# A change to a kernel

A Trainium2 kernel in Tile. Each change is traced through the code before it is run; then its result is given, and at the end why.

## The reference

~~~python
import math
import jax, jax.numpy as jnp
from jax import lax
import numpy as np
D_MODEL = 1024
BATCH = 1
SEQ = 1024
DEPTH = 2
N_META = 16
N_MIXERS = 2
N_ATTN_LAYERS = (DEPTH + 1) // 2
N_GLA_LAYERS = DEPTH // 2
DA_HEADS = 8
DA_HEAD_DIM = D_MODEL // DA_HEADS // 2
DA_V_DIM = 2 * DA_HEAD_DIM
Q_BLOCK = 128
GLA_HEADS = 4
GLA_KEY_DIM = D_MODEL // 2
GLA_VAL_DIM = D_MODEL
GLA_HK = GLA_KEY_DIM // GLA_HEADS
GLA_HV = GLA_VAL_DIM // GLA_HEADS
GLA_GATE_RANK = 16
GLA_GATE_NORM = 16.0
GLA_CHUNK = 64
GLA_IN_DIM = 2 * GLA_KEY_DIM + 2 * GLA_VAL_DIM + GLA_GATE_RANK
D_FF = 4 * D_MODEL
EPS = 1e-6
kernel_name = "hybrid_diffattn_gla_sqrelu"
def rmsnorm(x, w):
    xf = x.astype(jnp.float32)
    y = xf * lax.rsqrt(jnp.mean(xf * xf, axis=-1, keepdims=True) + EPS)
    return (y * w.astype(jnp.float32)).astype(x.dtype)
def lambda_init_for(layer_idx):
    return 0.8 - 0.6 * math.exp(-0.3 * layer_idx)
def alibi_slopes(n_heads):
    return 2.0 ** (-8.0 * jnp.arange(1, n_heads + 1, dtype=jnp.float32) / n_heads)
def diff_attention(x, w_in, lam_params, subln_w, w_out, lambda_init):
    B, L, _ = x.shape
    q, k, v = jnp.split(x @ w_in, [D_MODEL, 2 * D_MODEL], axis=-1)
    q = q.reshape(B, L, DA_HEADS, 2, DA_HEAD_DIM)
    k = k.reshape(B, L, DA_HEADS, 2, DA_HEAD_DIM)
    v = v.reshape(B, L, DA_HEADS, DA_V_DIM)
    lp = lam_params.astype(jnp.float32)
    lam = jnp.exp(jnp.sum(lp[0] * lp[1])) - jnp.exp(jnp.sum(lp[2] * lp[3])) + lambda_init
    slopes = alibi_slopes(DA_HEADS)[None, :, None, None, None]
    scale = DA_HEAD_DIM ** -0.5
    bounds = [(0, N_META)] + [(s, min(s + Q_BLOCK, L)) for s in range(N_META, L, Q_BLOCK)]
    outs = []
    for s, e in bounds:
        qb = q[:, s:e]
        kb = k[:, :e]
        vb = v[:, :e]
        scores = jnp.einsum('bqhcd,bkhcd->bhcqk', qb, kb).astype(jnp.float32) * scale
        dist = (jnp.arange(s, e)[:, None] - jnp.arange(e)[None, :]).astype(jnp.float32)
        scores = jnp.where(dist >= 0.0, scores - slopes * dist, -jnp.inf)
        p = jax.nn.softmax(scores, axis=-1)
        attn = p[:, :, 0] - lam * p[:, :, 1]
        outs.append(jnp.einsum('bhqk,bkhe->bqhe', attn.astype(vb.dtype), vb))
    o = jnp.concatenate(outs, axis=1)
    o = rmsnorm(o, subln_w) * (1.0 - lambda_init)
    return o.reshape(B, L, DA_HEADS * DA_V_DIM) @ w_out
def gla_chunk(S, q, k, v, glog):
    C = q.shape[2]
    b = jnp.cumsum(glog, axis=2)
    causal = jnp.tril(jnp.ones((C, C), dtype=bool))
    diff = b[:, :, :, None, :] - b[:, :, None, :, :]
    decay = jnp.exp(jnp.where(causal[:, :, None], diff, -jnp.inf))
    a = jnp.einsum('bhid,bhjd,bhijd->bhij', q, k, decay)
    o = jnp.einsum('bhij,bhje->bhie', a, v) + jnp.einsum('bhid,bhde->bhie', q * jnp.exp(b), S)
    b_last = b[:, :, -1:, :]
    S = jnp.exp(b_last[:, :, 0, :, None]) * S + jnp.einsum('bhjd,bhje->bhde', k * jnp.exp(b_last - b), v)
    return S, o
def gla(x, w_in, w_gate_up, gate_bias, norm_w, w_out):
    B, L, _ = x.shape
    splits = [GLA_KEY_DIM, 2 * GLA_KEY_DIM, 2 * GLA_KEY_DIM + GLA_VAL_DIM, 2 * GLA_KEY_DIM + 2 * GLA_VAL_DIM]
    q, k, v, g, gz = jnp.split(x @ w_in, splits, axis=-1)
    glog = jax.nn.log_sigmoid((gz @ w_gate_up + gate_bias).astype(jnp.float32)) / GLA_GATE_NORM
    def heads(t, d):
        return t.reshape(B, L, GLA_HEADS, d).transpose(0, 2, 1, 3).astype(jnp.float32)
    q = heads(q, GLA_HK) * (GLA_HK ** -0.5)
    k = heads(k, GLA_HK)
    v = heads(v, GLA_HV)
    glog = heads(glog, GLA_HK)
    S0 = jnp.zeros((B, GLA_HEADS, GLA_HK, GLA_HV), jnp.float32)
    S, o_meta = gla_chunk(S0, q[:, :, :N_META], k[:, :, :N_META], v[:, :, :N_META], glog[:, :, :N_META])
    n_real = L - N_META
    n_chunks = n_real // GLA_CHUNK
    def to_chunks(t):
        t = t[:, :, N_META:]
        return t.reshape(B, GLA_HEADS, n_chunks, GLA_CHUNK, t.shape[-1]).transpose(2, 0, 1, 3, 4)
    def step(state, inp):
        return gla_chunk(state, *inp)
    _, o_real = lax.scan(step, S, (to_chunks(q), to_chunks(k), to_chunks(v), to_chunks(glog)))
    o_real = o_real.transpose(1, 2, 0, 3, 4).reshape(B, GLA_HEADS, n_real, GLA_HV)
    o = jnp.concatenate([o_meta, o_real], axis=2).transpose(0, 2, 1, 3)
    o = rmsnorm(o, norm_w) * jax.nn.silu(g.reshape(B, L, GLA_HEADS, GLA_HV).astype(jnp.float32))
    return o.reshape(B, L, GLA_VAL_DIM).astype(x.dtype) @ w_out
def sq_relu_mlp(x, w_up, w_down):
    return jnp.square(jax.nn.relu(x @ w_up)) @ w_down
def setup_inputs(seed: int = 0) -> dict:
    key = jax.random.key(seed)
    ks = jax.random.split(key, 17)
    def nrm(k, shape, scale):
        return jax.random.normal(k, shape, jnp.float32) * scale
    return {
        "x": nrm(ks[0], (BATCH, SEQ, D_MODEL), 1.0),
        "meta_tokens": nrm(ks[1], (N_META, D_MODEL), 1.0),
        "mix_norm_w": 1.0 + nrm(ks[2], (DEPTH, D_MODEL), 0.02),
        "attn_w_in": nrm(ks[3], (N_ATTN_LAYERS, D_MODEL, 3 * D_MODEL), D_MODEL ** -0.5),
        "attn_lambda": nrm(ks[4], (N_ATTN_LAYERS, 4, DA_HEAD_DIM), 0.1),
        "attn_subln_w": 1.0 + nrm(ks[5], (N_ATTN_LAYERS, DA_V_DIM), 0.02),
        "attn_w_out": nrm(ks[6], (N_ATTN_LAYERS, DA_HEADS * DA_V_DIM, D_MODEL), (DA_HEADS * DA_V_DIM) ** -0.5),
        "gla_w_in": nrm(ks[7], (N_GLA_LAYERS, D_MODEL, GLA_IN_DIM), D_MODEL ** -0.5),
        "gla_w_gate_up": nrm(ks[8], (N_GLA_LAYERS, GLA_GATE_RANK, GLA_KEY_DIM), GLA_GATE_RANK ** -0.5),
        "gla_gate_bias": nrm(ks[9], (N_GLA_LAYERS, GLA_KEY_DIM), 0.02),
        "gla_norm_w": 1.0 + nrm(ks[10], (N_GLA_LAYERS, GLA_HV), 0.02),
        "gla_w_out": nrm(ks[11], (N_GLA_LAYERS, GLA_VAL_DIM, D_MODEL), GLA_VAL_DIM ** -0.5),
        "mlp_norm_w": 1.0 + nrm(ks[12], (DEPTH, D_MODEL), 0.02),
        "mlp_w_up": nrm(ks[13], (DEPTH, D_MODEL, D_FF), D_MODEL ** -0.5),
        "mlp_w_down": nrm(ks[14], (DEPTH, D_FF, D_MODEL), D_FF ** -0.5),
        "final_norm_w": 1.0 + nrm(ks[15], (D_MODEL,), 0.02),
    }
def reference(x, meta_tokens, mix_norm_w, attn_w_in, attn_lambda, attn_subln_w, attn_w_out,
              gla_w_in, gla_w_gate_up, gla_gate_bias, gla_norm_w, gla_w_out,
              mlp_norm_w, mlp_w_up, mlp_w_down, final_norm_w):
    B = x.shape[0]
    meta = jnp.broadcast_to(meta_tokens[None].astype(x.dtype), (B, N_META, D_MODEL))
    h = jnp.concatenate([meta, x], axis=1)
    for i in range(DEPTH):
        hn = rmsnorm(h, mix_norm_w[i])
        j = i // N_MIXERS
        if i % N_MIXERS == 0:
            h = h + diff_attention(hn, attn_w_in[j], attn_lambda[j], attn_subln_w[j], attn_w_out[j],
                                   lambda_init_for(i))
        else:
            h = h + gla(hn, gla_w_in[j], gla_w_gate_up[j], gla_gate_bias[j], gla_norm_w[j], gla_w_out[j])
        h = h + sq_relu_mlp(rmsnorm(h, mlp_norm_w[i]), mlp_w_up[i], mlp_w_down[i])
    return rmsnorm(h[:, N_META:], final_norm_w)
_drawn_inputs = setup_inputs
def setup_inputs(seed=0):
    import zlib
    import numpy as np
    out = dict(_drawn_inputs(seed))
    spreads = {}
    factors = {'attn_lambda': 4.83,
     'attn_subln_w': 2.917,
     'gla_gate_bias': 8.0,
     'gla_norm_w': 25.826,
     'final_norm_w': 8.161,
     'mlp_norm_w': 3.04}
    for name, (base, spread) in spreads.items():
        noise = np.random.default_rng([zlib.crc32(name.encode()), seed]).standard_normal(out[name].shape)
        drawn = base * np.exp(spread * noise) if base else spread * noise
        out[name] = __import__('jax').numpy.asarray(drawn.astype(out[name].dtype))
    for name, factor in factors.items():
        out[name] = (out[name] * factor).astype(out[name].dtype)
    return out
~~~

## The kernel

This version passes the check below. Parts that the changes do not touch are left out, as marked.

~~~python
import math
from contextlib import ExitStack
import concourse.bass as bass
import concourse.tile as tile
from concourse import mybir
from concourse._compat import with_exitstack
F32 = mybir.dt.float32
F32R = mybir.dt.float32r
I32 = mybir.dt.int32
U8 = mybir.dt.uint8
AF = mybir.ActivationFunctionType
ALU = mybir.AluOpType
AX = mybir.AxisListType
P = 128
D = 1024
KT = D // P
NMETA = 16
SEQ = 1024
L = SEQ + NMETA
NH = 8
GH = 4
EPS = 1e-6
LAM0 = 0.2
LEVELS = (64, 32, 16, 8, 4, 2, 1)
CH3 = ((0, 348), (348, 346), (694, 346))
CH2 = ((16, 512), (528, 512))
SP_MIXW, SP_MLPW, SP_FINW, SP_SUBW, SP_GB, SP_GNW, SP_N = 0, 16, 32, 40, 41, 45, 47
def col_chunks(n):
    if n <= 512:
        return [(0, n)]
    if n <= 1024:
        return [(0, n // 2), (n // 2, n // 2)]
    return list(CH3)
XB = tuple(range(22, 32)) + tuple(range(34, 40))
HB = (32, 33, 16, 17, 18, 19, 20, 21)
NP = 3
PAIRS = ((0, 3), (1, 4), (2, 5), (6, 7))
KPERM = (0, 1, 2, 6, 3, 4, 5, 7)
CT = ((0, 512), (512, 512))
CTAIL = ((0, 512), (512, 256), (768, 256))
@with_exitstack
def tile_hybrid_trunk(ctx, tc, hT, win, lamp, wout, gwin, gwz, gwup, gwout, wup, wdn,
                      small, ident_d, ones_d, dist_d, masks_d, out):
    nc = tc.nc
    uid = [0]
    def nm(s):
        uid[0] += 1
        return f"{s}_{uid[0]}"
    cpool = ctx.enter_context(tc.tile_pool(name="cpool", bufs=1))
    spool = ctx.enter_context(tc.tile_pool(name="spool", bufs=1))
    wpool = ctx.enter_context(tc.tile_pool(name="wpool", bufs=2))
    tpool = ctx.enter_context(tc.tile_pool(name="tpool", bufs=4))
    mpool = ctx.enter_context(tc.tile_pool(name="mpool", bufs=2))
    dpool = ctx.enter_context(tc.tile_pool(name="dpool", bufs=1, space=bass.MemoryType.DRAM))
    ppool = ctx.enter_context(tc.tile_pool(name="ppool", bufs=1, space=bass.MemoryType.PSUM))
    def slot(i, name, dt=F32, shape=(P, L)):
        return spool.tile(list(shape), dt, tag=f"s{i}", name=nm(name))
    BANKS = {"pj": 2, "s": 3, "tp": 2, "o": 1}
    def psum(tag):
        return ppool.tile([P, 512], F32, tag=tag, name=nm("ps"), bufs=BANKS[tag])
    cyc = [0]
    ALLB = ["pj", "pj", "s", "s", "s", "tp", "tp", "o"]
    def bank_any():
        t = ALLB[cyc[0] % 8]
        cyc[0] += 1
        return psum(t)
    def bank_pj():
        return psum("pj")
    def tmp(name):
        return tpool.tile([P, 520], F32, tag="tmp", name=nm(name))
    ident = cpool.tile([P, P], F32, name="ident")
    ones = cpool.tile([P, P], F32, name="ones")
    sm = cpool.tile([P, SP_N], F32, name="sm")
    nsd = cpool.tile([P, L], F32, tag="dist", name="nsd")
    one_b = cpool.tile([P, 1], F32, name="one_b")
# ... lines 76 to 83 left out
    def mlp_units(i):
        u = [(("up", i, p), None) for p in range(16)]
        return u + [(wdn[i, b, m], W7) for b in range(4) for m in range(KT)]
    units += mlp_units(0)
    for hd in range(GH):
        units += [(gwin[hd], W7)]
        if hd == 0:
            units += [(gwz, P)]
        units += [(gwin[4 + hd], W7)]
        units += [(gwin[8 + 2 * hd + e], W7) for e in range(2)]
        units += [(gwin[16 + 2 * hd + e], W7) for e in range(2)]
    units += [(gwout[m][:, :6 * P], 6 * P) for m in range(NP)]
    units += [(gwout[0:NP, :, 6 * P:].rearrange("m p c -> p m c"), NP * 2 * P)]
# ... lines 97 to 100 left out
    def w_dma(n):
        if n < len(units) and n not in raws:
# ... lines 103 to 107 left out
            raw = wpool.tile([P, KT * P], F32, tag="raw", name=nm("raw"))
            dst = raw[:, :w]
            if len(src.shape) == 3:
                dst = dst.rearrange("p (m c) -> p m c", m=src.shape[1])
            nc.sync.dma_start(dst, src)
            raws[n] = raw
    def w_split(n, alloc=None):
# ... lines 115 to 121 left out
        if alloc is None:
            wh = wpool.tile([P, KT * P], F32R, tag="wh", name=nm("wh"))
# ... lines 124 to 131 left out
            wl = wpool.tile([P, KT * P], F32R, tag="wl", name=nm("wl"))
# ... lines 133 to 137 left out
    def w_use(ahead=True):
        n = used[0]
        used[0] += 1
        w_split(n)
        if ahead:
            w_dma(n + 1)
            w_split(n + 1)
            w_dma(n + 2)
        return split[n]
    def mm3(ps, w, wc, xs, c0, n, k0=0, k1=None):
        wh, wl = w
        k1 = len(xs) if k1 is None else k1
        for j in range(k0, k1):
            xh, xl = xs[j]
            w0 = wc[j]
            nc.tensor.matmul(ps[:, :n], wh[:, w0:w0 + P], xh[:, c0:c0 + n], start=j == 0, stop=False)
            nc.tensor.matmul(ps[:, :n], wl[:, w0:w0 + P], xh[:, c0:c0 + n], start=False, stop=False)
            nc.tensor.matmul(ps[:, :n], wh[:, w0:w0 + P], xl[:, c0:c0 + n], start=False,
                             stop=j == len(xs) - 1)
    KCOLS = [k * P for k in range(KT)]
    def proj(xs, chunks, evict, bank, done=None, ahead=True):
        w = w_use(ahead)
        for c0, n in chunks:
            ps = bank()
            mm3(ps, w, KCOLS, xs, c0, n)
            evict(ps, c0, n)
            if c0 + n == L and done is not None:
                done()
            yield
    def proj_k(get_x, chunks, evicts, bank):
        w = [w_use() for _ in evicts]
        pss = [[bank() for _ in chunks] for _ in evicts]
        for k in range(KT):
            x = get_x(k)
            for u in range(len(evicts)):
                for (c0, n), ps in zip(chunks, pss[u]):
                    for pi, (wi, xi) in enumerate(((0, 0), (1, 0), (0, 1))):
                        nc.tensor.matmul(ps[:, :n], w[u][wi][:, k * P:(k + 1) * P], x[xi][:, c0:c0 + n],
                                         start=k == 0 and pi == 0, stop=k == KT - 1 and pi == 2)
        for u, ev in enumerate(evicts):
            for (c0, n), ps in zip(chunks, pss[u]):
                ev(ps, c0, n)
    def split_to(hi, lo, src):
        nc.scalar.copy(hi, src)
        nc.vector.tensor_sub(lo, src, hi.bitcast(F32))
    def drain(g):
        for _ in g:
            pass
    def make_x(h, wcol, sh, sl, s=slice(0, L)):
        xh = slot(sh, "xh", F32R)
        xl = slot(sl, "xl", F32R)
        w = sm[:, wcol:wcol + 1]
        nc.scalar.activation(xh[:, s], h[:, s], AF.Copy, scale=w)
        nc.vector.scalar_tensor_tensor(xl[:, s], h[:, s], w, xh[:, s].bitcast(F32), ALU.mult, ALU.subtract)
        return xh, xl
    def new_acc():
        return cpool.tile([P, L], F32, tag="rs", name=nm("rs"))
    def feed(acc, first, h, chunks):
        for c0, n in chunks:
            if first:
                nc.scalar.activation(acc[:, c0:c0 + n], h[:, c0:c0 + n], AF.Square)
            else:
                q = tmp("sq")
                nc.scalar.activation(q[:, :n], h[:, c0:c0 + n], AF.Square)
                nc.vector.tensor_add(acc[:, c0:c0 + n], acc[:, c0:c0 + n], q[:, :n])
    def finish_rs(acc, chunks, bank, square=False):
        for c0, n in chunks:
            ps = bank()
            nc.tensor.matmul(ps[:, :n], ones, acc[:, c0:c0 + n], start=True, stop=True)
            v = tmp("v")
            nc.vector.tensor_scalar(v[:, :n], ps[:, :n], 1.0 / D, EPS, ALU.mult, ALU.add)
            r = tmp("r")
            nc.scalar.activation(r[:, :n], v[:, :n], AF.Ln)
            nc.scalar.activation(r[:, :n], r[:, :n], AF.Exp, scale=-0.5)
# ... lines 212 to 217 left out
    def small_rs(ssq, add, cnt, lo, hi):
        w = mpool.tile([P, 16], F32, tag="nrm_w", name=nm("nw"))
        r = mpool.tile([P, 16], F32, tag="nrm_r", name=nm("nr"))
        t = mpool.tile([P, 16], F32, tag="nrm_t", name=nm("nt"))
        sl = slice(lo, hi)
        if add is None:
            nc.vector.tensor_scalar(w[:, sl], ssq[:, sl], 1.0 / cnt, EPS, ALU.mult, ALU.add)
        else:
            nc.vector.tensor_mul(t[:, sl], add[:, sl], add[:, sl])
            nc.vector.tensor_scalar(w[:, sl], ssq[:, sl], 1.0 / cnt, None, ALU.mult)
            nc.vector.scalar_tensor_tensor(w[:, sl], t[:, sl], EPS, w[:, sl], ALU.mult, ALU.add)
        nc.scalar.activation(t[:, sl], w[:, sl], AF.Ln)
        nc.scalar.activation(r[:, sl], t[:, sl], AF.Exp, scale=-0.5)
        nc.vector.tensor_mul(t[:, sl], r[:, sl], r[:, sl])
        nc.vector.tensor_mul(t[:, sl], t[:, sl], w[:, sl])
        nc.vector.tensor_scalar(t[:, sl], t[:, sl], -0.5, 1.5, ALU.mult, ALU.add)
        nc.vector.tensor_mul(r[:, sl], r[:, sl], t[:, sl])
        return r
    hs = [slot(34 + m if m < 6 else m - 6 + 30, "h") for m in range(KT)]
    early = []
    for n in range(2):
        raws[n] = wpool.tile([P, KT * P], F32, tag="raw", name=nm("raw"))
        early.append((wpool.tile([P, KT * P], F32R, tag="wh", name=nm("wh")),
                      wpool.tile([P, KT * P], F32R, tag="wl", name=nm("wl"))))
        split[n] = early[n]
    def early_dma(n, a, b):
        nc.sync.dma_start(raws[n][:, a:b], units[n][0][:, a:b])
    def early_split(n, a, b):
        wh, wl = early[n]
        nc.scalar.copy(wh[:, a:b], raws[n][:, a:b])
        nc.vector.tensor_sub(wl[:, a:b], raws[n][:, a:b], wh[:, a:b].bitcast(F32))
    def load_h0(m):
        nc.sync.dma_start(hs[m], hT[m * P:(m + 1) * P, :])
# ... lines 251 to 263 left out
    for m in range(KT):
# ... lines 265 to 267 left out
            early_split(1, 0, 256)
        elif m == 2:
            early_split(0, 256, W7)
            early_split(1, 256, W7)
        xs.append(make_x(hs[m], SP_MIXW + m, 2 * m, 2 * m + 1))
    acc = rs = new_acc()
    osp = [dpool.tile([P, 2, L], F32, tag=f"osp{h}", name=f"osp{h}") for h in range(NH)]
    LO, HI = slice(0, 64), slice(64, 128)
    subw = cpool.tile([P, 1], F32, name="subw")
    nlam = cpool.tile([P, 1], F32, name="nlam")
    def ev_scaled(dst, f):
        def ev(ps, c0, n):
            nc.vector.scalar_tensor_tensor(dst[:, c0:c0 + n], ps[:, :n], f, rs[:, c0:c0 + n], ALU.mult, ALU.mult)
        return ev
    def ev_rs(dst):
        def ev(ps, c0, n):
            nc.vector.tensor_mul(dst[:, c0:c0 + n], ps[:, :n], rs[:, c0:c0 + n])
        return ev
    def split_q(h, q):
        b = 16 + 8 * (h % 2)
        Q = [slot(b + c, "Q", F32R) for c in range(2)]
        nc.scalar.copy(Q[0][LO], q[LO])
        nc.scalar.copy(Q[1][HI], q[HI])
        nc.vector.tensor_sub(Q[0][HI], q[LO], Q[0][LO].bitcast(F32))
        nc.vector.tensor_sub(Q[1][LO], q[HI], Q[1][HI].bitcast(F32))
        return Q
    def split_k(h, k):
        b = 16 + 8 * (h % 2)
        KH = [slot(b + 2 + c, "KH", F32R) for c in range(2)]
        KL = [slot(b + 4 + c, "KL", F32R) for c in range(2)]
        for c, (a, o) in enumerate(((LO, HI), (HI, LO))):
            nc.scalar.copy(KH[c][a], k[a])
            nc.vector.tensor_sub(KL[c][a], k[a], KH[c][a].bitcast(F32))
            nc.sync.dma_start(KH[c].bitcast(F32)[o], KH[c].bitcast(F32)[a])
            nc.sync.dma_start(KL[c].bitcast(F32)[o], KL[c].bitcast(F32)[a])
        return KH, KL
    def turn_v(h, v):
        V = slot(16 + 8 * (h % 2) + 6, "V", F32, (P, 8, P))
        Vm = mpool.tile([NMETA, P], F32, tag="vm", name=nm("vm"))
        for g in range(2):
            tp = psum("tp")
            for j in range(4):
                kb = 4 * g + j
                nc.tensor.transpose(tp[:, j * P:(j + 1) * P], v[:, NMETA + kb * P:NMETA + (kb + 1) * P], ident)
            nc.scalar.copy(V[:, 4 * g:4 * g + 4, :].rearrange("p a b -> p (a b)"), tp)
        tp = psum("tp")
        nc.tensor.transpose(tp[:NMETA, :P], v[:, 0:NMETA], ident)
        nc.scalar.copy(Vm, tp[:NMETA, :P])
        return V, Vm
    def att_project(h, R):
        q = slot(32, "qst")
        yield from proj(xs, CH3, ev_scaled(q, 0.125), bank_pj, lambda: R.update(Q=split_q(h, q)))
        k = slot(33, "kst")
        yield from proj(xs, CH3, ev_rs(k), bank_pj, lambda: R.update(K=split_k(h, k)))
        v = slot(32, "vst")
        yield from proj(xs, CH3, ev_rs(v), bank_pj, lambda: R.update(V=turn_v(h, v)))
    def spill(dst, t, c0, n):
        hi = tpool.tile([P, 520], F32R, tag="tmp", name=nm("sh"))[:, :n]
        lo = tpool.tile([P, 520], F32R, tag="tmp", name=nm("sl"))[:, :n]
        split_to(hi, lo, t[:, :n])
        nc.sync.dma_start(dst[:, 0, c0:c0 + n], hi.bitcast(F32))
        nc.sync.dma_start(dst[:, 1, c0:c0 + n], lo.bitcast(F32))
    class Head:
        def __init__(self, h, R):
            self.h, self.R = h, R
            self.sums = mpool.tile([P, 2, 9], F32, tag="sums", name=nm("sums"))
            self.ssq = mpool.tile([P, 9], F32, tag="ssq", name=nm("ssq"))
            self.e, self.pt, self.osb = {}, {}, {}
        def score(self, i):
            if i == 0 and self.h > 0:
                nc.scalar.mul(nsd, nsd, 0.5)
            Q, (KH, KL), sums = self.R["Q"], self.R["K"], self.sums
            nk = NMETA + P * i
            off = 912 if i == 0 else 1024 - P * i
            q0 = 0 if i == 0 else NMETA + P * (i - 1)
            e = [slot(34 + 2 * (i % 3) + c, "e") for c in range(2)]
            st4 = mpool.tile([P, 16], F32, tag="mx", name=nm("mx"))
            mx = st4[:, 0:8].rearrange("p (c j) -> p c j", j=4)
            nmx, rho = st4[:, 8:10], st4[:, 10:12]
            chs = col_chunks(nk)
            for c in range(2):
                for j, (c0, n) in enumerate(chs):
                    ps = psum("s")
                    w = n
                    nc.tensor.matmul(ps[:, :w], Q[c][:, q0:q0 + P], KH[c][:, c0:c0 + w], start=True, stop=False)
                    nc.tensor.matmul(ps[:, :w], Q[c][:, q0:q0 + P], KL[c][:, c0:c0 + w], start=False, stop=True)
                    last = j == len(chs) - 1
                    nc.vector.tensor_tensor_reduce(
                        e[c][:, c0:c0 + n], ps[:, :n], nsd[:, off + c0:off + c0 + n], 1.0,
                        -3.0e38 if j == 0 else mx[:, c, j - 1:j], ALU.add, ALU.max,
                        mx[:, c, 3:4] if last else mx[:, c, j:j + 1])
                nc.vector.tensor_scalar(nmx[:, c:c + 1], mx[:, c, 3:4], -1.0, None, ALU.mult)
                nc.scalar.activation(e[c][:, :nk], e[c][:, :nk], AF.Exp, bias=nmx[:, c:c + 1],
                                     accum_out=sums[:, c, i:i + 1])
            nc.vector.reciprocal(rho[:, 0:1], sums[:, 1, i:i + 1])
            nc.vector.scalar_tensor_tensor(rho[:, 1:2], sums[:, 0, i:i + 1], nlam, rho[:, 0:1], ALU.mult, ALU.mult)
            nc.vector.scalar_tensor_tensor(e[0][:, :nk], e[1][:, :nk], rho[:, 1:2], e[0][:, :nk],
                                           ALU.mult, ALU.add)
            self.e[i] = e[0]
        def turn(self, i):
            a = self.e.pop(i)
            blocks = [(NMETA + P * b, b) for b in range(i)] + [(0, -1)]
            res = []
            for g in range(0, len(blocks), 4):
                part = blocks[g:g + 4]
                tp = psum("tp")
                pt = tmp("pt")
                w = P * len(part)
                if i == 0:
                    nc.tensor.transpose(tp[:NMETA, :P], a[:, 0:NMETA], ident)
                    nc.scalar.copy(pt[:NMETA, :P], tp[:NMETA, :P])
                else:
                    for j, (c0, b) in enumerate(part):
                        nc.tensor.transpose(tp[:, j * P:(j + 1) * P], a[:, c0:c0 + P], ident)
                    nc.scalar.copy(pt[:, :w], tp[:, :w])
                res += [(pt, j, b) for j, (_, b) in enumerate(part)]
            self.pt[i] = res
        def av(self, i):
            V, Vm = self.R["V"]
            res = self.pt.pop(i)
            o = psum("o")
            n = len(res)
            for d, (pt, j, b) in enumerate(res):
                s = slice(j * P, (j + 1) * P)
                if b < 0:
                    nc.tensor.matmul(o[:, :P], pt[:NMETA, s], Vm, start=d == 0, stop=d == n - 1)
                else:
                    nc.tensor.matmul(o[:, :P], pt[:, s], V[:, b, :], start=d == 0, stop=d == n - 1)
            g, lo = (0, 0) if i < 4 else (1, 4)
            if g not in self.osb:
                self.osb[g] = slot((23, 31)[g], "osb", F32, (P, 5, P))
            nc.vector.tensor_copy(self.osb[g][:, i - lo, :], o[:, :P])
            nc.scalar.activation(o[:, :P], o[:, :P], AF.Square, accum_out=self.ssq[:, i:i + 1])
            if i == 3:
                self.norm(0, 4)
            elif i == 8:
                self.norm(4, 9)
        def norm(self, lo, hi):
            r = small_rs(self.ssq, self.sums[:, 0, :], P, lo, hi)
            ob = self.osb[lo // 4]
            for j in range(hi - lo):
                nc.vector.tensor_scalar(ob[:, j, :], ob[:, j, :], r[:, lo + j:lo + j + 1], None, ALU.mult)
            idx = list(range(lo, hi))
            while idx:
                part, idx = idx[:4], idx[4:]
                tp = psum("tp")
                w = 0
                for i in part:
                    m = NMETA if i == 0 else P
                    nc.tensor.transpose(tp[:, w:w + m], ob[:m, i - lo, :], ident[:m, :m])
                    w += m
                t0 = 0 if part[0] == 0 else NMETA + P * (part[0] - 1)
                ot = tmp("ot")
                nc.scalar.activation(ot[:, :w], tp[:, :w], AF.Copy, scale=subw)
                if self.h == NH - 1:
                    if lo == 0:
                        op0.new_o(7)
                    op0.put_o(7, ot, t0, w)
                else:
                    spill(osp[self.h], ot, t0, w)
    q0t, k0t = slot(32, "qst"), slot(33, "kst")
    R0 = {}
    def first_ev(ev):
        return lambda ps, c0, n: late.append((ev, ps, c0, n))
    late = []
    for m in range(KT):
        if m == 0:
            nc.scalar.activation(acc, hs[m], AF.Square)
        else:
            sq = slot(16 + m, "sq")
            nc.scalar.activation(sq, hs[m], AF.Square)
            nc.vector.tensor_add(acc, acc, sq)
    finish_rs(acc, CH3, lambda: psum("o"))
    proj_k(lambda k: xs[k], CH3, [first_ev(ev_scaled(q0t, 0.125)), first_ev(ev_rs(k0t))], bank_any)
    for j, (ev, ps, c0, n) in enumerate(late):
        ev(ps, c0, n)
        if j == 2:
            R0["Q"] = split_q(0, q0t)
    R0["K"] = split_k(0, k0t)
    v0t = slot(32, "vst")
    v0b = iter(("tp", "pj", "pj"))
    drain(proj(xs, CH3, ev_rs(v0t), lambda: psum(next(v0b))))
    R0["V"] = turn_v(0, v0t)
    lp = tmp("lp")
    lq = mpool.tile([P, 4], F32, tag="lam", name="lq", bufs=1)
    nc.sync.dma_start(lp[:, :256], lamp)
    for j in range(2):
        nc.vector.scalar_tensor_tensor(lp[:, 256 + 64 * j:320 + 64 * j], lp[:, 128 * j:128 * j + 64], 1.0,
                                       lp[:, 128 * j + 64:128 * j + 128], ALU.mult, ALU.mult,
                                       accum_out=lq[:, j:j + 1])
    nc.scalar.activation(lq[:, 0:2], lq[:, 0:2], AF.Exp)
    nc.vector.tensor_sub(lq[:, 2:3], lq[:, 1:2], lq[:, 0:1])
    nc.vector.tensor_scalar(nlam, lq[:, 2:3], LAM0, None, ALU.subtract)
    nc.vector.tensor_scalar(subw, sm[:, SP_SUBW:SP_SUBW + 1], 1.0 - LAM0, None, ALU.mult)
    def reload(src, j, base, n=L):
        oh = slot(base[2 * j], "oh", F32R, (P, n))
        ol = slot(base[2 * j + 1], "ol", F32R, (P, n))
        nc.sync.dma_start(oh.bitcast(F32), src[:, 0, :])
        nc.sync.dma_start(ol.bitcast(F32), src[:, 1, :])
        return oh, ol
    class Cfg:
        def __init__(self, os, hsl, ops, tw):
            self.os, self.hsl, self.ops, self.tw = os, hsl, ops, tw
            self.subs = [(0, 260), (260, 260)] if tw == 520 else [(0, 512)]
            self.chunks = CH3 if tw == 520 else CT
            self.C = os[7:11]
            self.wop = list(os[11:16]) + list(hsl[2:4])
            self.raw = hsl[0:2]
            self.ring = (ops[0:16], os)
            self.acc = list(ops[16:20]) + list(hsl)
        def place(self, p):
            if p == 3:
                return list(self.os[:7])
            o = self.ops
            return [o[p], o[3 + 2 * p], o[4 + 2 * p], o[9 + 2 * p], o[10 + 2 * p]] + (
                [o[15 + 2 * p], o[16 + 2 * p]] if p < 2 else [o[19], "dist"])
# ... lines 484 to 486 left out
    def op_slot(i, name):
        if i == "dist":
            return cpool.tile([P, L], F32R, tag="dist", name=nm(name))
        return slot(i, name, F32R)
    def build_pair(cfg, p, xa, xb):
        tw = cfg.tw
        S0, Ha, La, Hb, Lb, H1, L1 = [op_slot(i, "xop") for i in cfg.place(p)]
        t0, t1, al = slice(0, tw), slice(tw, 2 * tw), slice(0, 2 * tw)
        T1, T2, T3, T4 = [tmp("T")[:, :tw] for _ in range(4)]
        nc.vector.tensor_sub(T1, xa[:, t1], xa[:, t0])
        split_to(S0[:, t0], S0[:, t1], xa[:, t0])
        nc.vector.tensor_sub(T2, xb[:, t1], T1)
        split_to(Ha[:, t1], La[:, t1], T2)
        nc.vector.tensor_sub(T3, xb[:, t1], xa[:, t1])
        split_to(Hb[:, t0], Lb[:, t0], T3)
        nc.vector.tensor_sub(T4, xb[:, t0], T2)
        split_to(H1[:, al], L1[:, al], xb[:, al])
        split_to(Hb[:, t1], Lb[:, t1], T4)
        split_to(Ha[:, t0], La[:, t0], T1)
        return {"B11": (S0[:, t0], S0[:, t1]), "T1": (Ha[:, t0], La[:, t0]), "T2": (Ha[:, t1], La[:, t1]),
                "T3": (Hb[:, t0], Lb[:, t0]), "T4": (Hb[:, t1], Lb[:, t1]),
                "B21": (H1[:, t0], L1[:, t0]), "B22": (H1[:, t1], L1[:, t1])}
    class OutProj:
        def __init__(self, cfg, osrc, on, hsrc, hm, wcol, kpart):
            self.__dict__.update(locals())
            self.os, self.hs, self.xw, self.X = {}, {}, {}, [None] * 4
            self.chunks = cfg.chunks
            self.s = slice(0, 2 * cfg.tw)
        def load_o(self, j):
            self.os[j] = reload(self.osrc[j], j, self.cfg.os, self.on)
        def new_o(self, j):
            self.os[j] = (slot(self.cfg.os[2 * j], "oh", F32R, (P, self.on)),
                          slot(self.cfg.os[2 * j + 1], "ol", F32R, (P, self.on)))
        def put_o(self, j, t, c0, n):
            oh, ol = self.os[j]
            nc.scalar.copy(oh[:, c0:c0 + n], t[:, :n])
            nc.vector.tensor_sub(ol[:, c0:c0 + n], t[:, :n], oh[:, c0:c0 + n].bitcast(F32))
        def load_h(self, m):
            a, b, c, d = self.cfg.hsl
            h = slot((a, b, c, d, a, d, b, a)[m], "h")
            nc.sync.dma_start(h[:, self.s], self.hsrc[m])
            self.hs[m] = h
        def run(self, m, w, wc, ks, bank):
            h = self.hs[m]
            for c0, n in self.chunks:
                ps = bank()
                mm3(ps, w, wc, [self.os[k] for k in ks], c0, n)
                nc.vector.tensor_add(h[:, c0:c0 + n], ps[:, :n], h[:, c0:c0 + n])
                yield
        def partial(self):
            for m in range(NP):
                self.load_h(m)
                w = w_use()
                yield from self.run(m, w, KCOLS, range(self.kpart), bank_pj)
        def finish_m(self, m):
            h = self.hs[m]
            nc.sync.dma_start(self.hm[m], h[:, self.s])
            x = h if m < 6 else slot(self.cfg.C[m - 4], "xw")
            nc.scalar.activation(x[:, self.s], h[:, self.s], AF.Copy, scale=sm[:, self.wcol + m:self.wcol + m + 1])
            self.xw[m] = x
            for p, (a, b) in enumerate(PAIRS):
                if m == b:
                    self.X[p] = build_pair(self.cfg, p, self.xw[a], self.xw[b])
        def rest(self):
            wB = w_use(ahead=False)
            nk = KT - self.kpart
            for m in (0, 3, 1, 4, 2, 5, 6, 7):
                if m < NP:
                    drain(self.run(m, wB, [(m * nk + q) * P for q in range(nk)], range(self.kpart, KT), bank_any))
                else:
                    self.load_h(m)
                    drain(self.run(m, w_use(), KCOLS, range(KT), bank_any))
                self.finish_m(m)
    def up_raw(layer, p):
        cfg = cfgs[layer]
        r = []
        for e in range(2):
            if p % 2 == 0:
                t = wpool.tile([P, KT * P], F32, tag="raw", name=nm("raw"))
            else:
                t = slot(cfg.raw[e], "raw", F32, (P, KT * P))
            nc.sync.dma_start(t, wup[layer, 2 * p + e])
            r.append(t)
        return r
    hm0 = [dpool.tile([P, L], F32, tag=f"hm0{m}", name=f"hm0{m}") for m in range(KT)]
    hm1 = [dpool.tile([P, SEQ], F32, tag=f"hm1{m}", name=f"hm1{m}") for m in range(KT)]
    op0 = OutProj(cfg0, osp, L, [hT[m * P:(m + 1) * P, :] for m in range(KT)], hm0, SP_MLPW, 7)
    def tail0():
        for j in range(7):
            op0.load_o(j)
            yield
    R = R0
    prev = []
    for h in range(NH):
        hd = Head(h, R)
        R = {}
        fill = att_project(h + 1, R) if h + 1 < NH else tail0()
        for i in range(9):
            prev.append((hd, i))
            if len(prev) > 2:
                prev[0][0].turn(prev[0][1])
            hd.score(i)
            next(fill, None)
            if len(prev) > 2:
# ... lines 591 to 599 left out
    PROD = (("A11", "B11"), ("S2", "T2"), ("S3", "T3"), ("A12", "B21"), ("A22", "T4"), ("S1", "T1"), ("S4", "B22"))
    def mlp(layer, op, hid, cfg, last_cb, tail):
# ... lines 602 to 606 left out
        def get_raw(p):
            if p not in raw:
                n = base + p
                raw[p] = raws[n] if n in raws else up_raw(layer, p)
            return raw[p]
        def wop(p, i):
# ... lines 613 to 616 left out
            if kind == "w":
                o = wpool.tile([P, KT * P], F32R, tag=t, name=nm("wop"))
# ... lines 619 to 623 left out
            if name == "S2":
                S[1], S[2] = tmp("S1")[:, :512], tmp("S2")[:, :512]
                nc.vector.tensor_add(S[1], a21, a22)
                nc.vector.tensor_sub(S[2], S[1], a11)
# ... lines 628 to 630 left out
            elif name == "S3":
                src = tmp("S3")[:, :512]
                nc.vector.tensor_sub(src, a11, a21)
            elif name == "S4":
                src = tmp("S4")[:, :512]
                nc.vector.tensor_sub(src, a12, S[2])
            else:
# ... lines 638 to 641 left out
        def part(ps, o, x, c0, n, kp, start, stop):
            xh, xl = x
            for q, (wi, xi) in enumerate(((0, xh), (512, xh), (0, xl))):
                nc.tensor.matmul(ps[:, :n], o[:, wi + kp * P:wi + (kp + 1) * P], xi[:, c0:c0 + n],
                                 start=start and q == 0, stop=stop and q == 2)
        rs2 = new_acc()
        bank = {}
        def product(p, i, si):
            o = wop(p, i)
            c0, n = subs[si]
            bank[i, si] = bank_any()
            for kp in range(4):
                part(bank[i, si], o, X[kp][PROD[i][1]], c0, n, kp, kp == 0, kp == 3)
# ... lines 655 to 674 left out
        def done(j, C):
            c = C[:, :2 * tw]
            nc.vector.scalar_tensor_tensor(c, c, 0.0, c, ALU.max, ALU.mult)
            nc.sync.dma_start(hid[j], c)
        for p in range(16):
# ... lines 680 to 685 left out
            if p == 0:
# ... lines 687 to 690 left out
                for kp in range(4):
                    for i in range(3):
                        for si, (c0, n) in enumerate(subs):
                            part(bank[i, si], wop(p, i), X[kp][PROD[i][1]], c0, n, kp, kp == 0, kp == 3)
                for i in range(3):
# ... lines 696 to 717 left out
            if 3 <= p < 11:
                m = p - 3
                for c0, n in ((0, tw), (tw, tw)):
                    q = tmp("hq")[:, :n]
                    nc.sync.dma_start(q, op.hm[m][:, c0:c0 + n])
                    if m == 0:
# ... lines 724 to 731 left out
        def load_hid(j):
            r = cfg.ring[(j // 8) % 2]
            hh = slot(r[2 * (j % 8)], "hh", F32R)
            hl = slot(r[2 * (j % 8) + 1], "hl", F32R)
            for c0, n in ((0, tw), (tw, tw)):
                t = tmp("hs")[:, :n]
                c = slice(c0, c0 + n)
                nc.sync.dma_start(t, hid[j][:, c])
                nc.vector.tensor_mul(t, t, rs2[:, c])
                split_to(hh[:, c], hl[:, c], t)
            H[j] = (hh, hl)
        def evict(m, ps, c0, n):
            a = acc[m][:, c0:c0 + n]
            nc.vector.tensor_add(a, ps[:, :n], a)
        for j in range(8):
            load_hid(j)
        for b in range(4):
            xs = [H[8 * b + k] for k in range(8)]
            if b == 3 and tail is not None:
                ws = []
                for m in range(KT):
                    if used[0] not in split:
                        w_split(used[0], [slot(cfg.ring[0][2 * m + e], "wlast", F32R, (P, KT * P)) for e in range(2)])
                    ws.append(w_use(ahead=False))
                for c0, n in tail:
                    for m in range(KT):
# ... lines 758 to 775 left out
    hid0 = [dpool.tile([P, L], F32, tag=f"hid{j}", name=f"hid0_{j}") for j in range(32)]
    hsp = [dpool.tile([P, SEQ], F32, tag=f"hsp{m}", name=f"hsp{m}") for m in range(KT)]
    st = {"xs": [], "acc": None}
    def cb0(m, hs, _):
        h = hs[m]
        if m == 0:
            st["acc"] = new_acc()
        nc.sync.dma_start(hsp[m], h[:, NMETA:])
        st["xs"].append(make_x(h, SP_MIXW + 8 + m, XB[2 * m], XB[2 * m + 1]))
        feed(st["acc"], m == 0, h, CH3)
    mlp(0, op0, hid0, cfg0, cb0, None)
# ... lines 787 to 789 left out
    gsp = [dpool.tile([P, 2, SEQ], F32, tag=f"gsp{m}", name=f"gsp{m}") for m in range(KT)]
    gm = cpool.tile([P, L], F32, tag="dist", name="gla_misc")
    masks = cpool.tile([P, len(LEVELS), 64], U8, name="masks")
    mraw = tpool.tile([P, len(LEVELS) * 64], I32, tag="tmp", name="mraw")
    nc.sync.dma_start(mraw, masks_d)
    nc.vector.tensor_copy(masks.rearrange("p a b -> p (a b)"), mraw)
    REAL = slice(NMETA, L)
    gz = slot(0, "gz")
    def gla_gz():
        w, _ = w_use()
        for c0, n in CH3:
            ps = bank_pj()
            for k, (xh, xl) in enumerate(xs):
                nc.tensor.matmul(ps[:, :n], w[:, k * P:(k + 1) * P], xh[:, c0:c0 + n], start=k == 0, stop=False)
                nc.tensor.matmul(ps[:, :n], w[:, k * P:(k + 1) * P], xl[:, c0:c0 + n], start=False, stop=k == KT - 1)
            t = tmp("gzt")
            nc.scalar.copy(t[:16, :n], ps[32:48, :n])
            nc.vector.tensor_add(t[:16, :n], ps[:16, :n], t[:16, :n])
            nc.vector.tensor_mul(gz[:16, c0:c0 + n], t[:16, :n], rs[:16, c0:c0 + n])
            yield
    def gla_project(hd, R):
        b = 1 + 6 * (hd % 2)
        wg = mpool.tile([16, P], F32, tag="wg", name=nm("wg"), bufs=1)
        q = slot(b, "gq")
        if hd == 0:
            proj_k(lambda k: xs[k], CH2, [ev_scaled(q, P ** -0.5)], bank_any)
            yield
            yield from gla_gz()
        else:
            yield from proj(xs, CH2, ev_scaled(q, P ** -0.5), bank_pj)
        nc.sync.dma_start(wg, gwup[:, hd * P:(hd + 1) * P])
        k = slot(b + 1, "gk")
        yield from proj(xs, CH3, ev_rs(k), bank_pj)
        V = [slot(b + 2 + e, "gV", F32, (P, 4, 256)) for e in range(2)]
        Vm = mpool.tile([NMETA, 256], F32, tag="vm", name=nm("gvm"))
        def turn(v, e):
            for g in range(2):
                tp = psum("tp")
                for j in range(4):
                    kb = 4 * g + j
                    nc.tensor.transpose(tp[:, j * P:(j + 1) * P],
                                        v[:, NMETA + kb * P:NMETA + (kb + 1) * P], ident)
                nc.scalar.copy(V[g][:, :, e * P:(e + 1) * P], tp.rearrange("p (a b) -> p a b", b=P))
            tp = psum("tp")
            nc.tensor.transpose(tp[:NMETA, :P], v[:, 0:NMETA], ident)
            nc.scalar.copy(Vm[:, e * P:(e + 1) * P], tp[:NMETA, :P])
# ... lines 836 to 838 left out
        G = []
        def gate(g, e):
            t = slot(13 + e, "gt")
            r = REAL
            nc.scalar.activation(t[:, r], g[:, r], AF.Abs)
            nc.scalar.activation(t[:, r], t[:, r], AF.Exp, scale=-1.0)
            nc.scalar.activation(t[:, r], t[:, r], AF.Ln, bias=one_b)
            nc.vector.scalar_tensor_tensor(t[:, r], g[:, r], 0.0, t[:, r], ALU.min, ALU.subtract)
            nc.scalar.activation(t[:, r], t[:, r], AF.Exp)
            nc.vector.tensor_mul(g[:, r], g[:, r], t[:, r])
        R.update(wg=wg, q=q, k=k, V=V, Vm=Vm, G=G)
        for e in range(2):
            g = slot(b + 4 + e, "gg")
            G.append(g)
            yield from proj(xs, CH2, ev_rs(g), bank_pj, lambda: gate(g, e))
    def gla_head(hd, R):
        wg, q, k, V, Vm, G = (R[n] for n in ("wg", "q", "k", "V", "Vm", "G"))
        gb = sm[:, SP_GB + hd:SP_GB + hd + 1]
        t1 = slot(15, "z1")
        t2 = slot(HB[0], "z2")
        for c0, n in CH3:
# ... lines 860 to 866 left out
        T = {1: slot(HB[3], "T1")}
        nc.scalar.activation(T[1], t1, AF.Exp, scale=-1.0 / 16)
        yield
        A = slot(HB[4], "A", F32, (P, 8, P))
# ... lines 871 to 881 left out
        for li in reversed(range(len(LEVELS))):
            s = LEVELS[li]
            ps = psum("s")
            for c in range(8):
                c0 = NMETA + P * c
                rhs = q[:, c0:c0 + P].rearrange("p (g two s) -> p g two s", two=2, s=s)[:, :, 1, :]
                M = 64 if s == 64 else P
                nc.tensor.matmul(ps[:M, c * 64:(c + 1) * 64], k[:, c0:c0 + M], rhs, start=True, stop=True)
            t0 = 0 if s <= 8 else NMETA
            Ts = T[s][:, t0 // s:L // s] if s <= 16 else T[s]
            qv = q[:, REAL].rearrange("p (g two s) -> p g two s", two=2, s=s)[:, :, 1, :]
            kv = k[:, t0:L].rearrange("p (g two s) -> p g two s", two=2, s=s)[:, :, 0, :]
            Tk = Ts.rearrange("p (g two) -> p g two", two=2)
            Tq = (T[s][:, NMETA // s:L // s] if s <= 16 else T[s]).rearrange("p (g two) -> p g two", two=2)
            ng, nq = (L - t0) // (2 * s), SEQ // (2 * s)
            if s == 1:
                qv, kv = qv[:, :, 0], kv[:, :, 0]
# ... lines 899 to 903 left out
            T[2 * s] = tall[:, toff:toff + ng]
            toff += ng
            nc.vector.tensor_mul(T[2 * s], Tk[:, :, 0], Tk[:, :, 1])
            M = 64 if s == 64 else P
            dst = A[:M].rearrange("p c (g two s) -> p c g two s", two=2, s=s)[:, :, :, 1, :]
            mk = masks[:M, li, :].rearrange("p (g s) -> p g s", s=s).unsqueeze(1).to_broadcast([M, 8, 64 // s, s])
            src = ps[:M].rearrange("p (c g s) -> p c g s", c=8, s=s)
            if s == 64:
                nc.scalar.copy(dst[:, :, 0, :], src[:, :, 0, :])
            else:
                nc.vector.copy_predicated(dst, mk, src)
            yield
        dec = T[128]
        khT = slot(HB[2], "khT", F32, (P, 8, P))
        khTm = gm[:NMETA, 768:896]
        for g in range(2):
            tp = psum("tp")
            for j in range(4):
                c = 4 * g + j
                nc.tensor.transpose(tp[:, j * P:(j + 1) * P], k[:, NMETA + c * P:NMETA + (c + 1) * P], ident)
            nc.scalar.copy(khT[:, 4 * g:4 * g + 4, :].rearrange("p a b -> p (a b)"), tp)
        tp = psum("tp")
        nc.tensor.transpose(tp[:NMETA, :P], k[:, 0:NMETA], ident)
        nc.scalar.copy(khTm, tp[:NMETA, :P])
        yield
        Sv = gm[:, 0:768].rearrange("p (r e) -> p r e", e=256)
        ssq = mpool.tile([P, 9], F32, tag="ssq", name=nm("gssq"))
        oS = [slot(HB[7], "oS", F32, (P, 4, 256)), slot(HB[5], "oS", F32, (P, 4, 256))]
        ps = psum("s")
        nc.tensor.matmul(ps[:, :256], khTm, Vm, start=True, stop=True)
        nc.vector.tensor_copy(Sv[:, 0, :], ps[:, :256])
        if hd == GH - 1:
            op1.new_o(6)
            op1.new_o(7)
        for c in range(8):
            Vc = V[c // 4][:, c % 4, :]
            if c < 7:
                ps = psum("s")
                nc.tensor.matmul(ps[:, :256], khT[:, c, :], Vc, start=True, stop=True)
                nc.vector.scalar_tensor_tensor(Sv[:, (c + 1) % 3, :], Sv[:, c % 3, :], dec[:, c:c + 1], ps[:, :256],
                                               ALU.mult, ALU.add)
            o = psum("s")
            c0 = NMETA + P * c
            nc.tensor.matmul(o[:, :256], A[:, c, :], Vc, start=True, stop=False)
            nc.tensor.matmul(o[:, :256], q[:, c0:c0 + P], Sv[:, c % 3, :], start=False, stop=True)
            nc.vector.tensor_copy(oS[c // 4][:, c % 4, :], o[:, :256])
            nc.scalar.activation(o[:, :256], o[:, :256], AF.Square, accum_out=ssq[:, c:c + 1])
            if c % 2 == 1:
                yield
            if c % 4 == 3:
                g = c // 4
                r = small_rs(ssq, None, 256, 4 * g, 4 * g + 4)
                for j in range(4):
                    nc.vector.tensor_scalar(oS[g][:, j, :], oS[g][:, j, :], r[:, 4 * g + j:4 * g + j + 1], None,
                                            ALU.mult)
                yield
                for e in range(2):
                    tp = psum("tp")
                    for j in range(4):
                        nc.tensor.transpose(tp[:, j * P:(j + 1) * P], oS[g][:, j, e * P:(e + 1) * P], ident)
                    ot = tmp("ot")
                    t0 = NMETA + 512 * g
                    nc.vector.scalar_tensor_tensor(ot[:, :512], tp, sm[:, SP_GNW + e:SP_GNW + e + 1],
                                                   G[e][:, t0:t0 + 512], ALU.mult, ALU.mult)
                    if hd == GH - 1:
                        op1.put_o(6 + e, ot, 512 * g, 512)
                    else:
                        spill(gsp[2 * hd + e], ot, 512 * g, 512)
    op1 = OutProj(cfg1, gsp, SEQ, hsp, hm1, SP_MLPW + 8, 6)
    def tail1():
        for j in range(6):
            op1.load_o(j)
            yield
    R = {}
    drain(gla_project(0, R))
    for hd in range(GH):
        core = gla_head(hd, R)
        R = {}
        fill = gla_project(hd + 1, R) if hd + 1 < GH else tail1()
        more = True
        while more:
            more = next(core, True) is None
            next(fill, None)
        drain(fill)
    drain(op1.partial())
    op1.rest()
    fin = {}
    def cb1(m, hs, ch):
        if "acc" not in fin:
            fin["acc"] = cpool.tile([P, L], F32, tag="dist", name="fin_acc")
        a = fin["acc"]
        feed(a, m == 0, hs[m], [ch])
        if m == KT - 1:
            finish_rs(a, [ch], bank_any)
            c0, n = ch
            for j in range(KT):
                hj = hs[j][:, c0:c0 + n]
                nc.vector.scalar_tensor_tensor(hj, hj, sm[:, SP_FINW + j:SP_FINW + j + 1], a[:, c0:c0 + n],
                                               ALU.mult, ALU.mult)
                nc.sync.dma_start(out[j * P:(j + 1) * P, c0:c0 + n], hj)
    hid1 = [dpool.tile([P, SEQ], F32, tag=f"hid{j}", name=f"hid1_{j}") for j in range(32)]
    mlp(1, op1, hid1, cfg1, cb1, CTAIL)
def _layout(inputs):
    import numpy as np
    f = {k: np.asarray(v) for k, v in inputs.items()}
    def units(w, order=tuple(range(KT))):
        m = w.shape[1] // P
        w = w.reshape(KT, P, m, P)[list(order)]
        return np.ascontiguousarray(w.transpose(2, 1, 0, 3)).reshape(m, P, KT * P)
    def cols(v):
        return v.reshape(-1, P).T
    hT = np.ascontiguousarray(np.concatenate([f["meta_tokens"], f["x"][0]], axis=0).T)
    gw = f["gla_w_in"][0]
    small = np.concatenate(
        [cols(f["mix_norm_w"].reshape(-1)), cols(f["mlp_norm_w"].reshape(-1)), cols(f["final_norm_w"]),
         cols(f["attn_subln_w"].reshape(-1)), cols(f["gla_gate_bias"].reshape(-1)), cols(f["gla_norm_w"].reshape(-1))],
        axis=1)
    p = np.arange(P)[:, None]
    c = np.arange(L)[None, :]
    dd = p - c + 912
    dist = (-0.5 * np.where(dd >= 0, dd, 1e30)).astype(np.float32)
    masks = np.zeros((P, len(LEVELS), 64), np.int32)
    j = np.arange(P)[:, None]
    n = np.arange(64)[None, :]
    for li, s in enumerate(LEVELS):
        masks[:, li, :] = (j // (2 * s) == n // s) & (j % (2 * s) < s)
    return {
# ... lines 1031 to 1047 left out
def kernel(**inputs):
# ... lines 1049 to 1056 left out
    for name, a in laid.items():
        arrays[f"in_{name}_dram"] = a
        args.append(nc.dram_tensor(f"in_{name}_dram", a.shape, _mybir.dt.from_np(a.dtype), kind="ExternalInput").ap())
    args.append(nc.dram_tensor("out_0_dram", (D, SEQ), _mybir.dt.float32, kind="ExternalOutput").ap())
# ... lines 1061 to 1066 left out
~~~

## The check

Each version is built for the chip and then run in the instruction-level simulator with its race detector on. The run must end, and the outputs must be finite and agree with the reference within bounds. A version can fail by a data race, a semaphore race, a deadlock, NaN or inf, wrong values, a read of memory that it has not written, or a refusal by the build. The simulator fills memory that was never written with NaN and refuses most reads of bytes that still belong to an earlier tile. Tile gives a tile its slot at its first write; tiles of one tag take their slots in the order in which the code first writes them, while other ready work may be reordered; a deadlock over slots is found when the kernel is built. The race detector takes semaphore waits and drains, with what follows from them, as order. Queue order serves between TensorE's matmuls and transposes, except in the row-tile case below; on another engine it does not order a compute instruction's write after an earlier compute instruction's read, whatever the distance. It also counts as data races, when nothing orders them, two engines on one PSUM bank and 32-partition quadrant, reads included; two matmuls from different row tiles of one tiling mode into one bank and quadrant; and two Pool instructions in which different Q7 cores both read or both write the same 16 partitions, the cores being counted from each operand's start partition. A wait on an engine's compute instruction covers its earlier compute instructions. Most reads of SBUF or PSUM bytes last written under another tensor's name are refused, padding included.

## Change 1, to the kernel above

~~~diff
--- before.py
+++ after.py
@@ -321,9 +321,8 @@
         yield from proj(xs, CH3, ev_rs(k), bank_pj, lambda: R.update(K=split_k(h, k)))
         v = slot(32, "vst")
         yield from proj(xs, CH3, ev_rs(v), bank_pj, lambda: R.update(V=turn_v(h, v)))
-    def spill(dst, t, c0, n):
-        hi = tpool.tile([P, 520], F32R, tag="tmp", name=nm("sh"))[:, :n]
-        lo = tpool.tile([P, 520], F32R, tag="tmp", name=nm("sl"))[:, :n]
+    def spill(dst, t, room, c0, n):
+        hi, lo = room.bitcast(F32R), t[:, :n].bitcast(F32R)
         split_to(hi, lo, t[:, :n])
         nc.sync.dma_start(dst[:, 0, c0:c0 + n], hi.bitcast(F32))
         nc.sync.dma_start(dst[:, 1, c0:c0 + n], lo.bitcast(F32))
@@ -424,7 +423,7 @@
                         op0.new_o(7)
                     op0.put_o(7, ot, t0, w)
                 else:
-                    spill(osp[self.h], ot, t0, w)
+                    spill(osp[self.h], ot, ob.rearrange("p a b -> p (a b)")[:, :w] if lo == 0 or t0 == 400 else ob[:, 4, :], t0, w)
     q0t, k0t = slot(32, "qst"), slot(33, "kst")
     R0 = {}
     def first_ev(ev):
@@ -968,7 +967,7 @@
                     if hd == GH - 1:
                         op1.put_o(6 + e, ot, 512 * g, 512)
                     else:
-                        spill(gsp[2 * hd + e], ot, 512 * g, 512)
+                        spill(gsp[2 * hd + e], ot, oS[g].rearrange("p a b -> p (a b)")[:, 512 * e:512 * e + 512], 512 * g, 512)
     op1 = OutProj(cfg1, gsp, SEQ, hsp, hm1, SP_MLPW + 8, 6)
     def tail1():
         for j in range(6):
~~~

### Trace

1. Hunks in order.
   - Hunk 1: `spill` takes a fourth argument, `room`. The two `tmp`-tag tiles go. `hi` becomes an F32R view of `room`, and `lo` an F32R view of the source `t` itself. The DMAs to `dst` keep their shapes.
   - Hunk 2: in `Head.norm`, `room` is part of `ob`, an `osb` tile [P,5,128] in slot 23 or 31.
   - Hunk 3: in `gla_head`, `room` is flat columns 512e to 512e+511 of `oS[g]`, a tile [P,4,256] in slot 21 (`HB[7]`) or 18 (`HB[5]`).
   - No PSUM bank, hand-written semaphore or DRAM index changes.

2. In-place split: can `lo` overwriting `t` lose data? `nc.scalar.copy(hi, src)` reads `t` first. `nc.vector.tensor_sub(lo, src, hi.bitcast(F32))` then reads and writes `t` at equal addresses, element by element. A partial overlap would matter on VectorE, but here each output element sits exactly on its own input. The copy's read precedes the subtraction, which also needs `hi` from that copy, so the data dependency orders the pair. Both F32R views keep 4-byte elements and the same rounding on write as before. `hi` and `lo` are views of tiles already in use, so no other tensor's name enters.

3. Attention, `lo == 0`: part is 0..3, and w = 16+3*128 = 400. `room` is flat columns 0..399 of `ob`, that is blocks 0, 1, 2 and 16 columns of block 3. All four transposes of the part read `ob` before `spill` is called, and no later part remains. Do later readers of `ob` exist? The `tensor_scalar` scaling came earlier, and `ssq` was taken from `o` in PSUM. Nothing later wants the old values.

4. Attention, `lo == 4`: the first part is 4..7, t0 = 16+128*3 = 400, w = 512, and `room` is blocks 0..3, all just transposed. The second part is [8], t0 = 16+128*7 = 912, w = 128, and its transpose reads `ob[:, 4, :]`, which the first spill did not touch. Its `room` is block 4 itself, read by that transpose beforehand. The widths 400, 512 and 128 match `t[:, :n]`.

5. Lifetimes in attention: `osb` now lives until its spill DMAs have read it. Slot 23 is next first written at the next head's `av(0)`, slot 31 at its `av(4)`; those DMAs depend on neither. Removing two `tmp` tiles per spill only lowers demand on that tag's four buffers. No cycle over slots appears.

6. GLA, g = 0, e = 0: the transposes read `oS[g][:, j, e * P:(e + 1) * P]` for j = 0..3, that is flat columns 256j to 256j+127: 0–127, 256–383, 512–639, 768–895. Then `spill(gsp[2 * hd + e], ot, oS[g]...[:, 512 * e:512 * e + 512], ...)` writes `hi` over flat 0–511. That range holds block j=0 and block j=1 at full width, including 128–255 and 384–511. Has anything read those yet?

7. GLA, g = 0, e = 1: the transposes read `oS[g][:, j, 128:256]`, flat 128–255, 384–511, 640–767, 896–1023. The first two lie in the range just overwritten. The program order is e=0 transposes, e=0 spill, e=1 transposes, so Tile's access history makes the latter wait for the `hi` write. They therefore read columns of the e=0 `hi`, which has already been transposed, scaled by `SP_GNW` and gated. Only j = 2, 3 are right. The e=1 `room`, 512–1023, is overwritten after its last reader and does not overlap the e=0 DMA's source.

8. Extent: the same happens for g = 1, where chunks 4 and 5 suffer, and for hd = 0, 1, 2; hd = 3 takes `put_o`. So `gsp[1]`, `gsp[3]` and `gsp[5]` hold wrong data for half of their 1024 tokens. `reload` brings them to `op1`, and they enter the output projection. The substituted values are another layout with the norm weight (scaled by 25.826) and gate applied twice, so the error is large rather than a rounding matter. They are written bytes of the same tensor and finite, so neither a read refusal nor NaN follows.

9. Weighing: the split and attention reuse close. The left-out part of `gla_head` lies before these lines and does not alter the column arithmetic. The GLA overwrite is certain on every schedule, properly ordered, and hence no race. Forecast: the build and run should end with finite outputs that disagree with the reference.

Verdict before the run: it gives wrong values (chance of passing: 3 in 100).

### Result

The version gave wrong values.

~~~text
output 0 (1, 1024, 1024): relative error 9.407e-01 (under 2e-2 is asked for); farthest at (0, 129, 754): -31.03755760192871 for 23.953426361083984
~~~

## Trying a fix

Step 7 found it: hunk 3's e = 0 `room` covers columns that the e = 1 transposes still need. The relative error of 9.407e-01, farthest at token 129 (-31.03 for 23.95), fits: that token is in block j = 1. Both transpose groups must precede either spill.

~~~diff
--- before.py
+++ after.py
@@ -957,4 +957,5 @@
                                             ALU.mult)
                 yield
+                ots = []
                 for e in range(2):
                     tp = psum("tp")
@@ -968,5 +969,7 @@
                         op1.put_o(6 + e, ot, 512 * g, 512)
                     else:
-                        spill(gsp[2 * hd + e], ot, oS[g].rearrange("p a b -> p (a b)")[:, 512 * e:512 * e + 512], 512 * g, 512)
+                        ots.append(ot)
+                for e, ot in enumerate(ots):
+                    spill(gsp[2 * hd + e], ot, oS[g].rearrange("p a b -> p (a b)")[:, 512 * e:512 * e + 512], 512 * g, 512)
     op1 = OutProj(cfg1, gsp, SEQ, hsp, hm1, SP_MLPW + 8, 6)
     def tail1():
~~~

All eight transposes of `oS[g]` now read the scaled values before a `hi` overwrites them, and the two rooms are disjoint halves of the tile. Two `ot` tiles live together, within the four `tmp` buffers, and the two `tp` banks suffice. For hd = 3 the list stays empty and `put_o` is unchanged. The attention rooms begin only after their transposes. The remaining risk is a smaller fault masked by the large error; a pass is likely. Chance of passing: 93 in 100.

The patched version passed the check.

The run confirms that the move of the e = 0 spill behind both transpose groups cures the fault; the patched version was not run on a chip. It keeps every reuse that the change introduced; the e = 0 `hi` write now waits for the e = 1 transposes. "must precede either spill" is too strong: by the same column count, a `room` of each block's own e half would also do (not run). No run tested the attention hunk alone.

## Why change 1 failed

The deciding rule comes from the code: a tile's columns may be reused only after their last reader. Tile keeps the program order of an overwrite and a later read, so it makes the wrong values repeatable and cannot restore the lost ones. Before the change, `spill` wrote `hi` to its own `tmp` tile, so `oS[g]` stayed whole for both halves. A chip would compute the same wrong values (not run).

The trace in hindsight. The forecast was right, by the true cause. Steps 6 and 7 decided it. Two details are false, both in step 1. The first is "a fourth argument": `spill` already took four, and `room` makes five, standing third. The second is "or 18 (`HB[5]`)": `HB[5]` is 19, and 18 is `HB[4]`, the slot of `A`. Nothing later used either. The in-place split and the attention rooms of steps 2 to 5 also stand in the patched version, so its pass supports their closing in the simulator. Step 9 set aside the left-out part of `gla_head` without guessing at it.

To carry over. When a change reuses a source tile as scratch, compare the flat columns that each such write covers with those that every later read of the old values takes, later trips of a loop included, using the tile's real strides.
